# A change to a kernel

A Trainium2 kernel in Tile. Each change is traced through the code before it is run; then its result is given, and at the end why.

## The inputs

From the reference program:

~~~python
D_MODEL = 1024
BATCH = 1
SEQ = 512
DEPTH = 2
HEAD_DIM = 64
N_TOK_HEADS = 12
N_KV_HEADS = 3
GQA_GROUP = N_TOK_HEADS // N_KV_HEADS
N_MEM_HEADS = 4
N_MEM = 256
Q_W = N_TOK_HEADS * HEAD_DIM
KV_W = N_KV_HEADS * HEAD_DIM
QM_W = N_MEM_HEADS * HEAD_DIM
IN_W = Q_W + 2 * KV_W + QM_W
MIX_WIDTH = Q_W + QM_W
D_FF = -(-8 * D_MODEL // (3 * 256)) * 256
N_MIXERS = 3
BLOCK = 128
A_RADIUS = 128
C_GROUPS = ((128, 1), (512, 4), (2048, 16))
ROPE_THETA = 500000.0
ROPE_DIMS = HEAD_DIM // 4
AXIAL_THETA = 10000.0
GRID_W = 64
EPS = 1e-6
N_A = (DEPTH + 2) // N_MIXERS
N_B = (DEPTH + 1) // N_MIXERS
ATTN_SCALE = HEAD_DIM ** -0.5
kernel_name = 'hybrid_interleaved_window_axial_dilated_encoder'
_drawn_inputs = setup_inputs
def setup_inputs(seed: int = 0) -> dict:
    key = jax.random.key(seed)
    ks = jax.random.split(key, 14)
    nrm = jax.random.normal
    f32 = jnp.float32
    return {
        'x': nrm(ks[0], (BATCH, SEQ, D_MODEL), f32),
        'mem': nrm(ks[1], (BATCH, N_MEM, D_MODEL), f32),
        'mem_norm_g': 1.0 + 0.02 * nrm(ks[2], (D_MODEL,), f32),
        'w_in': nrm(ks[3], (DEPTH, D_MODEL, IN_W), f32) * D_MODEL ** -0.5,
        'w_mem_kv': nrm(ks[4], (DEPTH, D_MODEL, 2 * QM_W), f32) * D_MODEL ** -0.5,
        'w_o': nrm(ks[5], (DEPTH, MIX_WIDTH, D_MODEL), f32) * MIX_WIDTH ** -0.5,
        'g_mix_pre': 1.0 + 0.02 * nrm(ks[6], (DEPTH, D_MODEL), f32),
        'g_mix_post': 1.0 + 0.02 * nrm(ks[7], (DEPTH, D_MODEL), f32),
        'attn_sink': 0.5 * nrm(ks[8], (N_A, N_TOK_HEADS), f32),
        'qk_norm_g': 1.0 + 0.02 * nrm(ks[9], (N_B, 2, HEAD_DIM), f32),
        'w_gate_up': nrm(ks[10], (DEPTH, D_MODEL, 2 * D_FF), f32) * D_MODEL ** -0.5,
        'w_down': nrm(ks[11], (DEPTH, D_FF, D_MODEL), f32) * D_FF ** -0.5,
        'g_ffn_pre': 1.0 + 0.02 * nrm(ks[12], (DEPTH, D_MODEL), f32),
        'g_ffn_post': 1.0 + 0.02 * nrm(ks[13], (DEPTH, D_MODEL), f32),
    }
def setup_inputs(seed=0):
    import zlib
    import numpy as np
    out = dict(_drawn_inputs(seed))
    spreads = {}
    factors = {'mem_norm_g': 4.064,
     'attn_sink': 64.0,
     'qk_norm_g': 8.0,
     'g_ffn_pre': 2.764,
     'g_ffn_post': 3.769}
    for name, (base, spread) in spreads.items():
        noise = np.random.default_rng([zlib.crc32(name.encode()), seed]).standard_normal(out[name].shape)
        drawn = base * np.exp(spread * noise) if base else spread * noise
        out[name] = __import__('jax').numpy.asarray(drawn.astype(out[name].dtype))
    for name, factor in factors.items():
        out[name] = (out[name] * factor).astype(out[name].dtype)
    return out
~~~

## The kernel

This version passes the check below. Parts that the changes do not touch are left out, as marked.

~~~python
import bisect
import itertools
from contextlib import ExitStack
import numpy as np
import concourse.bass as bass
from concourse import mybir
F32 = mybir.dt.float32
F32R = mybir.dt.float32r
AF = mybir.ActivationFunctionType
OP = mybir.AluOpType
AX = mybir.AxisListType
P = 128
S = 512
NT = S // P
D = 1024
KD = D // P
DEPTH = 2
NH = 12
NG = 3
NMH = 4
HD = 64
NMEM = 256
DFF = 2816
NF = DFF // P
EPS = 1e-6
NPART = 2
WPART = 2
BIG = 1e37
LOTS = ((0, 8), (8, 14), (14, 22))
PACE = [{'lag': 1.692, 'vlag': 0.479, 'jstep': 0.213, 'kstep': 0.375, 'klag': 0.742, 'qoff': [0.212, 0.126, 0.099], 'qlag': 1.02, 'late': 0.252, 'moff': -0.235, 'mdur': 0.562, 'mlag': 0.697, 'kw': [1, 0, 2, 0], 'mw': [2, 1, 1, 0], 'qw': [1, 0, 0, 1, 3, 3, 3, 3], 'hoff': 1.262, 'ow': 10.288, 'ox': 14.385, 'od': 0.906, 'hstep': 0.872, 'hlag': 1.742, 'hjstep': 0.135, 'hvlag': 0.751, 'owm': [3, 3, 3, 3, 3, 2, 0, 1], 'q0step': 0.27, 'q0off': -0.032, 'q0lag': 0.919, 'm0off': -0.078, 'm0dur': 0.002, 'm0lead': 1.887, 'mlead': 1.201, 'qlead': 0.921, 'q0lead': 1.555, 'qstep': 1.002, 'tw': [0, 0, 0, 1, 0, 1, 0, 0], 'h2off': 0}, {'lag': 1.824, 'vlag': 0.535, 'jstep': 0.218, 'kstep': 0.777, 'klag': 1.715, 'qoff': [-0.027, -0.162, -0.027], 'qlag': 1.189, 'late': 2.15, 'moff': -0.088, 'mdur': 0.384, 'mlag': 1.205, 'kw': [0, 0, 0, 0], 'mw': [2, 2, 0, 3], 'qw': [1, 0, 0, 0, 0, 3, 1, 1], 'hoff': 0, 'ow': 12.899, 'ox': 15.498, 'od': 0.513, 'hstep': 0.946, 'hlag': 1.847, 'hjstep': 0.295, 'hvlag': 0.568, 'owm': [3, 3, 3, 0, 3, 2, 0, 3], 'q0step': 0.718, 'q0off': -0.018, 'q0lag': 1.136, 'm0off': -1.059, 'm0dur': 0.171, 'm0lead': 2.465, 'mlead': 3.162, 'qlead': 1.895, 'q0lead': 1.42, 'qstep': 0.998, 'tw': [0, 1, 2, 3, 1, 0, 1, 0], 'h2off': 0.016}]
def _unit_layout(w, k0, nk, c0, nc_):
    v = w[k0 * P:(k0 + nk) * P, c0:c0 + nc_].reshape(nk, P, nc_)
    return v.transpose(1, 0, 2).reshape(P, nk * nc_)
AXIAL = np.concatenate([np.arange(0, 16), np.arange(32, 48), np.arange(16, 32), np.arange(48, 64)])
def _pack(w_in, w_mem_kv, w_o, w_gate_up, w_down):
    wkv = np.empty((DEPTH, 4, P, 768), np.float32)
    wq = np.empty((DEPTH, 4, 2, P, 1024), np.float32)
    wm = np.empty((DEPTH, 4, P, 1024), np.float32)
    wo = np.empty((DEPTH, 2, KD // 2, P, 1024), np.float32)
    wgu = np.empty((DEPTH, NF, 2, P, 1024), np.float32)
    wd = np.empty((DEPTH, 2, NF // 2, P, 1024), np.float32)
    qk = NH * HD + NG * HD
    cols = (np.arange(0, qk, HD)[:, None] + AXIAL[None, :]).reshape(-1)
    w_in = w_in.copy()
# ... lines 45 to 61 left out
    return dict(wkv=wkv, wq=wq, wm=wm, wo=wo, wgu=wgu, wd=wd)
# ... lines 63 to 69 left out
    def tab(pos, n, theta):
        e = (np.arange(0, n, 2, dtype=np.float32) / np.float32(n)).astype(np.float64)
        inv = (np.float64(theta) ** -e).astype(np.float32)
        ang = (pos.astype(np.float32)[:, None] * inv[None, :]).astype(np.float64)
        return np.cos(ang).astype(np.float32), np.sin(ang).astype(np.float32)
# ... lines 75 to 83 left out
def _rows(ap, n):
    return bass.AP(tensor=ap.tensor, offset=ap.offset, ap=[[0, P], [1, n]])
class Forms:
    def __init__(self, trunk, keep, tmp, hp):
        self.tr, self.nc = trunk, trunk.nc
        two = lambda pool, k, tag: [pool.tile([P, k, 256], F32R, tag=f"{tag}{z}", name=tag, bufs=1) for z in range(2)]
        self.a1, self.a22, self.a21 = two(keep, KD, "a1"), two(keep, 4, "a22"), two(tmp, 4, "a21")
        self.as1 = tmp.tile([P, KD, 256], F32, tag="as1", name="as1", bufs=1)
        self.tmp, self.hp, self.s, self.left = tmp, hp, None, []
    def new_s(self):
        sf = [[self.hp.tile([P, 4, S], F32R, tag=f"h{q}{z}", name="sf", bufs=1) for z in range(2)] for q in range(2)]
        self.s = {n: [sf[i // 2][z][:, :, i % 2 * 256:i % 2 * 256 + 256] for z in range(2)]
                  for i, n in enumerate(("nS1", "S2", "S3", "S4"))}
    def plain(self, z, k, q):
        return self.a1[z][:, k] if q == 0 else (self.a21, self.a22)[k // 4][z][:, k % 4]
    def form(self, name, z, k):
        if name in ("A11", "A12"):
            return self.a1[z][:, k + 4 * (name == "A12")]
        return self.a22[z][:, k] if name == "A22" else self.s[name][z][:, k]
    def turn(self, t, h):
# ... lines 104 to 107 left out
        for b in range(2):
            tp = tr.ps.tile([P, 4, P], F32, tag="t", name="tp", bufs=2)
# ... lines 110 to 125 left out
    def finish(self):
        tr, v = self.tr, self.nc.vector
        for c, a21, s1 in self.left:
            s2, s3, s4 = [self.temp(f"s{i}") for i in (2, 3, 4)]
            v.scalar_tensor_tensor(s2, s1, -1.0, self.as1[:, :4, c], op0=OP.mult, op1=OP.subtract)
            v.tensor_sub(s3, self.as1[:, :4, c], a21)
            v.scalar_tensor_tensor(s4, s2, -1.0, self.as1[:, 4:, c], op0=OP.mult, op1=OP.subtract)
            for n, x in (("S2", s2), ("nS1", s1), ("S3", s3), ("S4", s4)):
                tr.split(self.s[n][0][:, :, c], self.s[n][1][:, :, c], x)
    def temp(self, tag, n=1):
        return self.tmp.tile([P, 4, P], F32, tag="t" + tag, name=tag, bufs=n)
class Trunk:
    def __init__(self, tc, a):
        self.tc, self.nc, self.a = tc, tc.nc, a
    def pool(self, stack, name, side="left", **kw):
        return stack.enter_context(self.tc.tile_pool(name=name, bufs=1, side=side, reuse_waits="tile", **kw))
    def psum(self, stack, name):
        return stack.enter_context(self.tc.tile_pool(name=name, bufs=1, space=bass.MemoryType.PSUM,
                                                      reuse_waits="tile"))
    def unit(self, src, side=0, pool=None, parts=1, put=None, x=0, dst=None, key=None):
        nc, n = self.nc, src.shape[-1]
        def load():
            raw = self.wraw.tile([P, 1024], F32, tag="raw", name="raw", bufs=3)
            hi, lo = [(pool or self.whl).tile([P, 1024], F32R, tag=z, name=f"w{z}", bufs=4) for z in ("hi", "lo")]
            nc.sync.dma_start(raw[:, :n], src)
            return raw, hi, lo
        def part(t, c0, c1):
            raw, hi, lo = t
            self.split(hi[:, c0:c1], lo[:, c0:c1], raw[:, c0:c1], side)
        if put is None:
            t = load()
            for z in range(parts):
                part(t, z * n // parts, (z + 1) * n // parts)
            return t[1:]
        box = []
        def first():
            box.append(load())
            dst[key] = box[0][1:]
            part(box[0], 0, n // NPART)
        put(x, first)
        for z in range(1, NPART):
            put(x + z / 4, lambda z=z: part(box[0], z * n // NPART, (z + 1) * n // NPART))
    def side(self, l, key, u):
        return PACE[l][key][u]
    def mm3(self, out, lh, ll, rh, rl, first, last):
        mm = self.nc.tensor.matmul
        mm(out, lh, rh, start=first, stop=False)
        mm(out, lh, rl, start=False, stop=False)
        mm(out, ll, rh, start=False, stop=last)
    def split(self, hi, lo, src, pool=0):
        nc = self.nc
        if pool & 2:
            nc.gpsimd.tensor_scalar(hi, src, 1.0, 1.0, op0=OP.mult, op1=OP.mult)
        else:
            nc.scalar.activation(hi, src, AF.Copy)
        if pool & 1:
            nc.gpsimd.tensor_tensor(lo, src, hi.bitcast(F32), op=OP.subtract)
        else:
            nc.vector.tensor_sub(lo, src, hi.bitcast(F32))
    def split_scaled(self, hi, lo, src, r):
        self.nc.scalar.activation(hi, src, AF.Copy, scale=r)
        self.nc.vector.scalar_tensor_tensor(lo, src, r, hi.bitcast(F32), op0=OP.mult, op1=OP.subtract)
    def rstd(self, r, ss, n):
        g = self.nc.gpsimd
        g.tensor_scalar(r, ss, 1.0 / n, EPS, op0=OP.mult, op1=OP.add)
        g.tensor_tensor(r, r, self.mhalf[:, :r.shape[1]], op=OP.pow)
    def mean_square(self, x, ss, scratch):
        self.nc.scalar.activation(scratch, x, AF.Square, scale=D ** -0.5, accum_out=ss)
    def first_half(self, ss):
        e = self.small.tile([P, 1], F32, tag="e", name="e", bufs=8)
        self.nc.gpsimd.tensor_scalar(e, ss, 1.0, EPS, op0=OP.mult, op1=OP.add)
        return e
    def rstd2(self, r, e, ss):
        g = self.nc.gpsimd
        g.tensor_tensor(r, e, ss, op=OP.add)
        g.tensor_tensor(r, r, self.mhalf[:, :1], op=OP.pow)
    def norm_pool(self, stack):
        self.npool = self.pool(stack, "norm", side="right")
    def gain(self, src, tag):
        g = self.npool.tile([P, D], F32, tag=tag, name="gain", bufs=1)
        self.nc.sync.dma_start(g, _rows(src, D))
        return g
    def pre_norm(self, xt, g, his, los, t, scratch, nq=4, rs=None, h=None, parts=1):
        nc = self.nc
        if h is None:
            h = self.hbuf.tile([P, D], F32, tag="h", name="h", bufs=2)
        ss = self.small.tile([P, 2], F32, tag="ss", name="ss", bufs=4)
        r = rs[:, t:t + 1] if rs is not None else self.small.tile([P, 1], F32, tag="r", name="r", bufs=4)
# ... lines 214 to 225 left out
        def turn():
            for b in range(2):
                tp = self.ps.tile([P, 4, P], F32, tag="t", name="tp", bufs=2)
                for k in range(4):
                    nc.tensor.transpose(tp[:, k], h[:, (4 * b + k) * P:(4 * b + k + 1) * P], self.ident)
                k0 = 4 * b
                sl = (slice(None), slice(k0 % nq, k0 % nq + 4), slice(t * P, (t + 1) * P))
                self.split(his[k0 // nq][sl], los[k0 // nq][sl], tp)
        return turn
    def scale_rows(self, rs):
        self.rs = rs
        self.rq = self.small.tile([P, NT], F32, tag="rq", name="rq", bufs=2)
        self.nc.gpsimd.tensor_scalar(self.rq, rs, -(HD ** -0.5), 1.0, op0=OP.mult, op1=OP.mult)
    def new_rs(self):
        return self.small.tile([P, NT], F32, tag="rs", name="rs", bufs=3)
    def bank(self):
        tag, bufs = (("acc", 2), ("acc", 2), ("s", 3), ("s", 3), ("s", 3), ("pv", 1))[self.nbank % 6]
        self.nbank += 1
        return self.ps.tile([P, 512], F32, tag=tag, name="ps", bufs=bufs)
    def new_hT(self):
        self.hT = [[self.hp.tile([P, 4, S], F32R, tag=f"h{q}{z}", name="hT", bufs=1) for q in range(2)]
                   for z in range(2)]
        return self.hT
    def ready(self, key):
        if key in self.late:
            self.late.pop(key)()
    def hslice(self, z, k, c0, c1):
        return self.hT[z][k // 4][:, k % 4, c0:c1]
    def mem_pieces(self, l, mk, put, x0, dx, lag, xw):
        w, ps = {}, []
        for u in range(4):
            self.unit(self.a["wm"][l, u], self.side(l, "mw", u), put=put, x=xw[u], dst=w, key=u)
        def prod(u, m):
            if u == 0:
                ps.append(self.ps.tile([P, 512], F32, tag="s", name="ps", bufs=3))
            for k in (2 * u, 2 * u + 1):
                ms = (slice(None), k, slice(m * P, (m + 1) * P))
                c = slice((k % 2) * 512, (k % 2) * 512 + 512)
                self.mm3(ps[m], self.mT[:, 0][ms], self.mT[:, 1][ms], w[u][0][:, c], w[u][1][:, c],
                         k == 0, k == KD - 1)
            if u < 3:
                return
            kv = ps[m].rearrange("p (z h d) -> p z h d", z=2, d=HD)
            k2 = self.core.tile([P, 4, 3 * HD], F32R, tag="q2", name="k2", bufs=3)
            r = self.rm[:, m:m + 1]
            self.split_scaled(k2[:, :, :HD], k2[:, :, HD:P], kv[:, 0], r)
            self.again(k2)
            self.split_scaled(mk["v"][:, m, :, :HD], mk["v"][:, m, :, HD:], kv[:, 1], r)
            put(x0[3] + dx[3] + m * dx[3] / 2 + lag, lambda: self.keys(k2, mk["a"], mk["b"], m, 4))
        for u in range(4):
            for m in range(2):
                put(x0[u] + m * dx[u] / 2, lambda u=u, m=m: prod(u, m))
    def again(self, k2):
        self.nc.gpsimd.tensor_scalar(k2[:, :, P:], k2[:, :, :HD].bitcast(F32), 1.0, 1.0, op0=OP.mult, op1=OP.mult)
    def keys(self, k2, ka, kb, t, n):
        nc = self.nc
        tp = self.ps.tile([P, 4, P], F32, tag="t", name="tp", bufs=2)
        for h in range(n):
            nc.tensor.transpose(tp[:, h].bitcast(F32R), k2[:, h, :P], self.identr)
        c = slice(t * P, (t + 1) * P)
        nc.scalar.activation(ka[:, :, c], tp[:, :n], AF.Copy)
        tp = self.ps.tile([P, 4, P], F32, tag="t", name="tp", bufs=2)
        for h in range(n):
            nc.tensor.transpose(tp[:, h].bitcast(F32R), k2[:, h, HD:], self.identr)
        nc.vector.tensor_copy(kb[:, :, c], tp[:, :n])
    def rope_a(self, x, t, n):
        v = self.nc.vector
        tmp = self.core.tile([P, 4, 16], F32, tag="rt", name="rt", bufs=2)
        cs, sn = self.ropet[:, 0, t], self.ropet[:, 1, t]
        v.tensor_mul(tmp[:, :n, 0:8], x[:, :n, 8:16], sn[:, None, 0:8].to_broadcast([P, n, 8]))
        v.tensor_mul(tmp[:, :n, 8:16], x[:, :n, 0:8], sn[:, None, 8:16].to_broadcast([P, n, 8]))
        v.tensor_mul(x[:, :n, 0:16], x[:, :n, 0:16], cs[:, None, :].to_broadcast([P, n, 16]))
        v.tensor_add(x[:, :n, 0:16], x[:, :n, 0:16], tmp[:, :n])
    def rope_b(self, x, t, n, z):
        nc = self.nc
        v = nc.vector
        sq = self.core.tile([P, 4, HD], F32, tag="rt", name="sq", bufs=2)
        ss = self.small.tile([P, 4], F32, tag="ss4", name="ss4", bufs=2)
        nc.scalar.activation(sq[:, :n], x[:, :n], AF.Square)
        v.tensor_reduce(ss[:, :n], sq[:, :n], axis=AX.X, op=OP.add)
        r = self.small.tile([P, 4], F32, tag=f"r4{z}", name="r4", bufs=2 if z else 12)
# ... lines 307 to 309 left out
        tmp = self.core.tile([P, 4, HD], F32, tag="rt", name="rt", bufs=2)
# ... lines 311 to 317 left out
    def rope(self, l, x, t, n, z):
        return self.rope_a(x, t, n) if l == 0 else self.rope_b(x, t, n, z)
    def kv_pieces(self, l):
        nc = self.nc
        self.ka = self.core.tile([P, NG, S], F32R, name="ka", tag="ka")
        self.kb = self.core.tile([P, NG, S], F32R, name="kb", tag="kb")
        self.vs = self.core.tile([P, NT, NG, P], F32R, name="vs", tag="vs")
        w = self.wkv if l == 0 else [self.unit(self.a["wkv"][l, u], side=self.side(l, "kw", u)) for u in range(4)]
        def prod(t, st, u):
            self.ready(t)
            if u == 0:
                st["ps"] = self.ps.tile([P, 512], F32, tag="acc", name="ps", bufs=2)
            ps = st["ps"]
            for k in (2 * u, 2 * u + 1):
                c = slice((k % 2) * 384, (k % 2) * 384 + 384)
                self.mm3(ps[:, :384], self.hslice(0, k, t * P, t * P + P), self.hslice(1, k, t * P, t * P + P),
                         w[u][0][:, c], w[u][1][:, c], k == 0, k == KD - 1)
            if u == 3:
                kv = ps[:, :384].rearrange("p (z h d) -> p z h d", z=2, d=HD)
                r = self.rs[:, t:t + 1]
                self.split_scaled(self.vs[:, t, :, :HD], self.vs[:, t, :, HD:], kv[:, 1], r)
                kx = self.core.tile([P, 4, HD], F32, tag="qx", name="kx", bufs=3)
                ins = nc.scalar.activation(kx[:, :NG], kv[:, 0], AF.Copy, scale=r).ins
                if l:
                    with self.tc.issue_after(ins):
                        z, ks = t // 2, slice(t % 2 * 4, t % 2 * 4 + 4)
                        nc.sync.dma_start(self.mT[:, z, ks].bitcast(F32), self.spill[:, z, ks])
                self.rope(l, kx, t, NG, 1)
                st["k2"] = self.core.tile([P, 4, 3 * HD], F32R, tag="q2", name="k2", bufs=3)
                self.split(st["k2"][:, :NG, :HD], st["k2"][:, :NG, HD:P], kx[:, :NG])
                self.again(st["k2"][:, :NG])
# ... lines 349 to 354 left out
    def q_pieces(self, l, c, qTs, put, x0, lead):
# ... lines 356 to 360 left out
        def prod(t, st, u):
            self.ready(t)
            if c not in qTs:
                qTs[c] = self.core.tile([P, 4, S], F32R, tag="qT", name="qT", bufs=2)
            if u == 0:
                st["ps"] = self.ps.tile([P, 512], F32, tag="acc", name="ps", bufs=2)
            ps = st["ps"]
            for k in (2 * u, 2 * u + 1):
                cs = slice((k % 4) * 256, (k % 4) * 256 + 256)
                self.mm3(ps[:, :256], self.hslice(0, k, t * P, t * P + P), self.hslice(1, k, t * P, t * P + P),
                         w[k // 4][0][:, cs], w[k // 4][1][:, cs], k == 0, k == KD - 1)
            if u == 3:
                qx = self.core.tile([P, 4, HD], F32, tag="qx", name="qx", bufs=3)
                q = ps[:, :256].rearrange("p (h d) -> p h d", d=HD)
                if l == 1 and c < 3:
                    nc.scalar.activation(qx, q, AF.Copy, scale=self.rs[:, t:t + 1])
                else:
                    nc.scalar.activation(qx, q, AF.Copy, scale=self.rq[:, t:t + 1])
                if c < 3:
                    self.rq4[c, t] = self.rope(l, qx, t, 4, 0)
                st["q2"] = self.core.tile([P, 4, 3 * HD], F32R, tag="q2", name="q2", bufs=3)
                self.split(st["q2"][:, :, :HD], st["q2"][:, :, HD:P], qx)
        def stage(t, st):
            if c:
                tp = self.ps.tile([P, 4, P], F32, tag="acc", name="tp", bufs=2)
            else:
                tp = self.ps.tile([P, 4, P], F32, tag="t", name="tp", bufs=2)
            for h in range(4):
                nc.tensor.transpose(tp[:, h].bitcast(F32R), st["q2"][:, h, :P], self.identr)
            nc.scalar.activation(qTs[c][:, :, t * P:(t + 1) * P], tp, AF.Copy)
        out = []
        for t in range(NT):
            st = {}
            out.append(([lambda t=t, st=st, u=u: prod(t, st, u) for u in range(4)],
                        lambda t=t, st=st: stage(t, st)))
        return out
    def score(self, hd, i):
        nc = self.nc
        nk, sink = hd["nk"], hd["sink"]
        if i == 0:
            hd["rng"] = [(max(0, z - 1), min(NT, z + 2)) if sink is not None else (0, nk) for z in range(NT)]
            hd["nm"] = self.small.tile([P, 4], F32, tag="nm", name="nm", bufs=4)
            hd["den"] = self.small.tile([P, 4], F32, tag="den", name="den", bufs=4)
# ... lines 404 to 407 left out
        s = self.ps.tile([P, 512], F32, tag="s", name="s", bufs=3)
# ... lines 409 to 411 left out
        p = self.core.tile([P, self.pbufs[0]], F32, tag="p", name="p", bufs=self.pbufs[1])
        src = s
        if sink is not None:
            off = (k0 - i + 1) * P
            nc.vector.tensor_tensor_reduce(p[:, :n], s[:, :n], self.mask[:, off:off + n], scale=1.0,
# ... lines 417 to 419 left out
        else:
            nc.vector.tensor_reduce(nm[:, i:i + 1], s[:, :n], axis=AX.X, op=OP.max if hd["norm"] else OP.min)
        bias, scale = nm[:, i:i + 1], -1.0
        if hd["norm"]:
            r = self.rq4[hd["hg"] // 4, i][:, hd["hg"] % 4:hd["hg"] % 4 + 1]
            bias, scale = self.small.tile([P, 1], F32, tag="nb", name="nb", bufs=6), r
            nc.vector.tensor_scalar(bias, nm[:, i:i + 1], r, -1.0, op0=OP.mult, op1=OP.mult)
        nc.scalar.activation(p[:, :n], src[:, :n], AF.Exp, bias=bias, scale=scale, accum_out=den[:, i:i + 1])
        hd["p"].append(p)
        if i == NT - 1:
            self.normalise(hd)
    def score_mem(self, hd, i):
        nc = self.nc
        if i == 0:
            hd["rng"] = [(0, 2)] * NT
            hd["nm"] = self.small.tile([P, 4], F32, tag="nm", name="nm", bufs=4)
            hd["den"] = self.small.tile([P, 4], F32, tag="den", name="den", bufs=4)
            hd["p"] = []
        nm, den = hd["nm"], hd["den"]
        s = self.ps.tile([P, 2, NMEM], F32, tag="s", name="s", bufs=3)
# ... lines 440 to 444 left out
        for z in range(2):
            p = self.core.tile([P, self.pbufs[0]], F32, tag="p", name="p", bufs=self.pbufs[1])
            nc.scalar.activation(p[:, :NMEM], s[:, z], AF.Exp, bias=nm[:, i + z:i + z + 1], scale=-1.0,
                                 accum_out=den[:, i + z:i + z + 1])
            hd["p"].append(p)
        if i == 2:
            self.normalise(hd)
    def normalise(self, hd):
        nc, sink, nm, den = self.nc, hd["sink"], hd["nm"], hd["den"]
        rd = self.small.tile([P, 4], F32, tag="rd", name="rd", bufs=4)
        if sink is not None:
            es = self.small.tile([P, 4], F32, tag="es", name="es", bufs=3)
            nc.scalar.activation(es, nm, AF.Exp, bias=self.sink[:, sink:sink + 1], scale=1.0)
            nc.vector.tensor_add(den, den, es)
        nc.vector.reciprocal(rd, den)
        for z, (k0, k1) in enumerate(hd["rng"]):
            n = (k1 - k0) * P
            self.pooled = nc.gpsimd.tensor_scalar(hd["p"][z][:, :n], hd["p"][z][:, :n], rd[:, z:z + 1], 1.0,
                                                  op0=OP.mult, op1=OP.mult)
    def turn(self, hd, j):
# ... lines 465 to 467 left out
        tp = self.ps.tile([P, 4, P], F32, tag="t", name="tp", bufs=2)
# ... lines 469 to 471 left out
        th = self.core.tile([P, 4, P], F32R, tag="th", name="th", bufs=4)
        tl = self.core.tile([P, 4, P], F32R, tag="tl", name="tl", bufs=4)
# ... lines 474 to 476 left out
    def value(self, hd, j):
        nc = self.nc
        if j == 0:
            hd["o"] = self.ps.tile([P, S], F32, tag="pv", name="o", bufs=1)
# ... lines 481 to 490 left out
        tmp = self.core.tile([P, S], F32, tag="tmp", name="tmp", bufs=2)
        nc.scalar.activation(tmp[here], o[there], AF.Copy)
        nc.vector.tensor_add(self.tok[here, hg // 2], o[here], tmp[here])
    def consts(self, glob, tmp):
        nc, a = self.nc, self.a
        self.ropet = glob.tile([P, 2, NT, 16], F32, name="ropet")
        nc.gpsimd.dma_start(self.ropet.rearrange("p a t d -> p (a t d)"), a["ropea"])
        self.sink = glob.tile([P, NH], F32, name="sink")
        self.nsink = glob.tile([P, NH], F32, name="nsink")
        nc.gpsimd.dma_start(self.sink, _rows(a["attn_sink"], NH))
        nc.gpsimd.tensor_scalar(self.nsink, self.sink, -1.0, 1.0, op0=OP.mult, op1=OP.mult)
        rt = tmp.tile([P, 2, NT, HD], F32, name="ropeb")
        nc.gpsimd.dma_start(rt.rearrange("p a t d -> p (a t d)"), a["ropeb"])
        g = tmp.tile([P, 2, HD], F32, name="qkg")
        nc.gpsimd.dma_start(g.rearrange("p z d -> p (z d)"), _rows(a["qk_norm_g"], 2 * HD))
        nc.gpsimd.tensor_scalar(g[:, 0], g[:, 0], HD ** -0.5, 1.0, op0=OP.mult, op1=OP.mult)
        self.gt = glob.tile([P, 2, 2, NT, HD], F32, name="gt")
# ... lines 508 to 513 left out
    def mixer(self, l, mkp, late, tokp):
        nc = self.nc
        pc = PACE[l]
        if l == 0:
            self.mask = self.core.tile([P, 3 * P], F32, name="mask", tag="mask")
# ... lines 519 to 521 left out
        self.rq4 = {}
        def put(x, f):
            bisect.insort(items, (x, next(count), f), key=lambda z: (-z[0], -z[1]))
        def lay(tiles, x0, dx, lag, due):
            for t, (prods, last) in enumerate(tiles):
                for u, f in enumerate(prods):
                    put(x0 + (t + u / len(prods)) * dx, f)
                put(min(x0 + (t + 1) * dx + lag, due(t) - 0.001), last)
        def keys():
            for m in range(2):
                self.ready(("m", m))
            mk.update({z: mkp.tile([P, NMH, NMEM], F32R, name=f"km{z}", tag=f"km{z}", bufs=1) for z in "ab"})
            mk["v"] = mkp.tile([P, 2, NMH, P], F32R, name="vm", tag="vm", bufs=1)
        def tok():
            if l == 0:
                nc.sync.dma_start(self.spill, self.mT.bitcast(F32))
            self.tok = tokp.tile([P, KD, S], F32, tag="tok", name="tok", bufs=1)
        def heads():
            for hg in range(NH + NMH):
                c, h = divmod(hg, 4)
                hd = dict(hg=hg, norm=l == 1 and c < 3, q=lambda c=c, h=h: qT[c][:, h], sink=hg if l == 0 and c < 3 else None)
                if c < 3:
                    hd.update(nk=NT, ka=lambda c=c: self.ka[:, c], kb=lambda c=c: self.kb[:, c],
                              v=lambda j, c=c: self.vs[:, j, c])
                else:
                    hd.update(nk=2, ka=lambda h=h: mk["a"][:, h], kb=lambda h=h: mk["b"][:, h],
                              v=lambda j, h=h: mk["v"][:, j, h])
                x0 = hg if c < 3 else NH + (hg - NH) * pc["hstep"]
                for i in range(0, NT, 1 if c < 3 else 2):
                    if c < 3:
                        put(x0 + i / 4, lambda hd=hd, i=i: self.score(hd, i))
                    else:
                        put(x0 + (i / 4 + pc["h2off"]) * pc["hstep"], lambda hd=hd, i=i: self.score_mem(hd, i))
                for j in range(hd["nk"]):
                    x = x0 + (pc["lag"] + j * pc["jstep"] if c < 3 else pc["hlag"] + j * pc["hjstep"])
                    put(x, lambda hd=hd, j=j: self.turn(hd, j))
                    put(x + pc["vlag" if c < 3 else "hvlag"], lambda hd=hd, j=j: self.value(hd, j))
# ... lines 559 to 561 left out
        self.late = late
        for z, key in enumerate(list(late)):
# ... lines 564 to 571 left out
        xw = [xm[0] - pc["m0lead"], xm[1] - pc["m0lead"] + 0.01, xm[2] - pc["mlead"], xm[3] - pc["mlead"] + 0.01]
# ... lines 573 to 577 left out
        xs = [max(2 * z + 1 + pc["lag"] + pc["vlag"] + 3 * pc["jstep"], 7 + 4 * pc["qstep"] + pc["qoff"][2] + pc["hoff"]) + 0.01
              for z in range(6)]
# ... lines 580 to 585 left out
    def post_norm(self, t, og, y, e, ss, gn, resid, dst, rs, h=None):
        nc = self.nc
        xt = self.npool.tile([P, D], F32, tag="x", name="xt", bufs=2)
        nc.sync.dma_start(xt, resid[t])
        r = self.small.tile([P, 1], F32, tag="ro", name="ro", bufs=4)
        self.rstd2(r, e, ss)
        for z in range(2):
            c = slice(512 * z, 512 * z + 512)
            nc.vector.scalar_tensor_tensor(y[:, c], og[z], r, xt[:, c], op0=OP.mult, op1=OP.add)
            if gn is None and t == NT - 1:
                nc.sync.dma_start(dst[t][:, c], y[:, c])
        if gn is not None or t < NT - 1:
            nc.sync.dma_start(dst[t], y)
        if gn is not None:
            return self.pre_norm(y, gn, self.hT and self.hT[0], self.hT and self.hT[1], t, xt, rs=rs, h=h)
    def junk(self):
        return self.npool.tile([P, 512], F32, tag="junk", name="junk", bufs=1)
    def prod(self, ps, get, nk, k, t, wu):
        c = slice((k % 2) * 512, (k % 2) * 512 + 512)
        self.mm3(ps, get(0, k, t), get(1, k, t), wu[0][:, c], wu[1][:, c], k == 0, k == nk - 1)
    def heads_out(self, l, put, xw, xs, x0, dx):
        self.nbank = 0
        self.wo, self.po, self.th = {}, [], {}
        for u in range(4):
            self.unit(self.a["wo"][l, 0, u], self.side(l, "owm", u), put=put, x=xw + u / 4, dst=self.wo, key=u)
        def part(k):
            if k % 4 == 0:
                self.th[k // 4] = [self.hp.tile([P, 4, S], F32R, tag=f"h{k // 4}{z}", name="th", bufs=1)
                                   for z in range(2)]
            self.split(self.th[k // 4][0][:, k % 4], self.th[k // 4][1][:, k % 4], self.tok[:, k],
                       self.side(l, "tw", k))
        def prod(k):
            if k == 0:
                self.po.extend(self.bank() for _ in range(2))
            for t in range(2):
                self.prod(self.po[t], self.heads, KD, k, t, self.wo[k // 2])
        for k in range(KD):
            put(xs[k], lambda k=k: part(k))
        for k in range(NH // 2):
            put(max(x0 + k * dx, xs[k] + 0.001), lambda k=k: prod(k))
    def heads(self, z, k, t):
        return self.th[k // 4][z][:, k % 4, t * P:(t + 1) * P]
    def mix_out(self, l, forms, resid, dst):
        a, nc = self.a, self.nc
        g, gn = self.gain(a["g_mix_post"][l], "gpost"), self.gain(a["g_ffn_pre"][l], "gpre")
        po = self.po + [self.bank() for _ in range(2)]
        w1 = []
        for u in range(4):
            for k in (2 * u, 2 * u + 1):
                for t in range(0 if k >= NH // 2 else 2, NT):
                    self.prod(po[t], self.heads, KD, k, t, self.wo[u])
            w1.append(self.unit(a["wo"][l, 1, u], parts=WPART, side=self.side(l, "owm", 4 + u)))
        ss, e, y = [], [], []
        for t in range(NT):
            ss.append(self.small.tile([P, 2], F32, tag="ss2", name="ss2", bufs=4))
            y.append(self.npool.tile([P, D], F32, tag=f"y{t}", name="y", bufs=1))
            self.mean_square(po[t], ss[t][:, 0:1], self.junk())
            e.append(self.first_half(ss[t][:, 0:1]))
            nc.vector.tensor_mul(y[t][:, :512], po[t], g[:, :512])
        late = {}
        for t in range(NT):
            ps = self.bank()
            for k in range(KD):
                if t == NT - 1 and k == KD // 2:
                    late.pop(1)()
                self.prod(ps, self.heads, KD, k, t, w1[k // 2])
            if t == 2:
                late.pop(0)()
            self.mean_square(ps, ss[t][:, 1:2], self.junk())
            nc.vector.tensor_mul(y[t][:, 512:], ps, g[:, 512:])
            h = self.npool.tile([P, D], F32, tag="h", name="h", bufs=2)
            self.post_norm(t, [y[t][:, 512 * z:512 * z + 512] for z in range(2)], y[t], e[t], ss[t][:, 1:2], gn, resid,
                           dst, None, h)
            late[t] = lambda t=t, h=h: forms.turn(t, h)
        return late
    def down(self, get, w, fs, c, o, head=None):
        nc = self.nc
        for h in range(2):
            ps = head["ps"] if h == 0 else [self.tagged(z) for z in ("s", "pv", "acc", "acc")]
            for u in range(len(fs) // 2):
                wu = head["w"] if (h, u) == (0, 0) else self.unit(w[h, fs[0] // 2 + u])
                for t in range(0 if h or u else 2, NT):
                    self.down_prod(ps[t], get, fs, u, t, wu)
# ... lines 669 to 674 left out
    def down_prod(self, ps, get, fs, u, t, wu):
        for z in range(2):
            k = 2 * u + z
            c = slice(z * 512, z * 512 + 512)
            self.mm3(ps, get(0, k, t), get(1, k, t), wu[0][:, c], wu[1][:, c], k == 0, k == len(fs) - 1)
    def tagged(self, tag):
        return self.ps.tile([P, 512], F32, tag=tag, name="ps", bufs={"acc": 2, "s": 3, "pv": 1, "t": 2}[tag])
    def ffn_out(self, get, w, fs, o, head, gpost, gpre, resid, dst, rs):
        nc = self.nc
        g = self.gain(gpost, "gpost")
        gn = self.gain(gpre, "gpre") if gpre is not None else None
        ss = self.small.tile([P, NT, 2], F32, tag="sso", name="sso", bufs=2)
        nu = len(fs) // 2
        def join(ps, t, h):
            c = slice(512 * h, 512 * h + 512)
            nc.vector.tensor_add(o[t][:, c], o[t][:, c], ps)
            self.mean_square(o[t][:, c], ss[:, t, h:h + 1], self.junk())
            if h == 0:
                e.append(self.first_half(ss[:, t, 0:1]))
            nc.vector.tensor_mul(o[t][:, c], o[t][:, c], g[:, c])
        e, ps = [], head["ps"]
        for u in range(nu):
            wu = head["w"] if u == 0 else self.unit(w[0, fs[0] // 2 + u])
            for t in range(0 if u else 2, NT):
                self.down_prod(ps[t], get, fs, u, t, wu)
        for t in range(NT):
            join(ps[t], t, 0)
        wu = [self.unit(w[1, fs[0] // 2 + u]) for u in range(nu)]
        if gn is not None:
            self.new_hT()
        late = {}
        for t in range(NT):
            ps = self.tagged(("s", "pv", "acc", "acc")[t])
            for u in range(nu):
                self.down_prod(ps, get, fs, u, t, wu[u])
            if gn is not None and t >= 2:
                late.pop(t - 2)()
            join(ps, t, 1)
            late[t] = self.post_norm(t, [o[t][:, 512 * z:512 * z + 512] for z in range(2)], o[t], e[t], ss[:, t, 1:2],
                                     gn, resid, dst, rs)
        if rs is not None:
            self.scale_rows(rs)
        return late
    def ffn(self, l, pools, forms, late, done):
        nc = self.nc
        f32r = lambda pool, shape, tag, n=1: pool.tile(shape, F32R, tag=tag, name=tag, bufs=n)
        F, o, gu, tmp = {}, [], pools["gu"], None
        w, raw, st = {}, {}, {}
        def units(f):
            w[f] = [self.unit(self.a["wgu"][l, f, b]) for b in range(2)]
        def plain(f, b, q, pg):
            c = slice(256 * q, 256 * q + 256)
            for k in range(KD):
                s = slice(k * P, (k + 1) * P)
                self.mm3(pg[b][:, c], w[f][b][0][:, s], w[f][b][1][:, s], forms.plain(0, k, q), forms.plain(1, k, q),
                         k == 0, k == KD - 1)
        def hidden(i):
            return [f32r(pools["f"], [P, S], f"f{z}{i}") for z in range(2)]
        def temp(tag, n=512):
            return tmp.tile([P, n], F32, tag=tag, name=tag, bufs=2 if n == 512 else 1)
        def act(f, pg):
            s = temp("s")
            nc.scalar.activation(s, pg[0], AF.Silu)
            nc.vector.tensor_mul(s, s, pg[1])
            F[f] = hidden(f)
            self.split(F[f][0], F[f][1], s)
        def pair(f, key, src, n=1024):
            hi, lo = [self.whl.tile([P, 1024], F32R, tag=z, name=f"w{z}", bufs=4) for z in ("hi", "lo")]
            self.split(hi[:, :n], lo[:, :n], src)
            st[f][key] = (hi, lo)
        def prep_a(f):
            st[f] = {}
            src = self.a["wgu"][l, f]
            ra = self.wraw.tile([P, 1024], F32, tag="raw", name="raw", bufs=3)
            nc.sync.dma_start(ra, src[0])
            raw[f] = ra
            pair(f, "a", ra)
        def load_b(f):
            src = self.a["wgu"][l, f]
            ru, rb = [gu.tile([P, 1024], F32, tag=z, name=z, bufs=2) for z in ("ru", "rb")]
            nc.sync.dma_start(rb, src[1])
            nc.vector.tensor_add(ru[:, :512], raw[f][:, :512], rb[:, :512])
            nc.vector.tensor_add(rb[:, :512], rb[:, :512], rb[:, 512:])
            st[f].update(ru=ru, rb=rb)
        def prep_c(f):
            ru, rb = st[f]["ru"], st[f]["rb"]
            nc.vector.tensor_add(ru[:, 512:], ru[:, :512], rb[:, 512:])
            pair(f, "c", ru)
        def prep_b(f):
            pair(f, "b", st[f]["rb"])
        def prep_d(f):
            nc.vector.tensor_add(raw[f][:, 512:], raw[f][:, 512:], st[f]["ru"][:, 512:])
            pair(f, "d", raw[f][:, 512:], 512)
        def seven(f, out, key, z, form, start):
            wh, wl = st[f][key]
            for k in range(4):
                s = slice((4 * z + k) * P, (4 * z + k + 1) * P)
                mm = nc.tensor.matmul
                rh, rl = forms.form(form, 0, k), forms.form(form, 1, k)
                mm(out, wh[:, s], rh, start=start and k == 0, stop=False, skip_group_check=True)
                mm(out, wl[:, s], rh, start=False, stop=False, skip_group_check=True)
                mm(out, wh[:, s], rl, start=False, stop=k == 3, skip_group_check=True)
        def copy(f, tag, src):
            st[f][tag] = temp(tag, 256)
            nc.scalar.activation(st[f][tag], src, AF.Copy)
        def p1(f):
            st[f]["x"] = self.tagged("s")[:, :256]
            seven(f, st[f]["x"], "a", 0, "A11", True)
            copy(f, "p1", st[f]["x"])
        def p2(f):
            z = self.tagged("acc")[:, :256]
            seven(f, z, "a", 1, "A12", True)
            s = st[f]["s"] = temp("s")
            nc.vector.tensor_add(s[:, :256], z, st[f]["p1"])
            nc.scalar.activation(s[:, :256], s[:, :256], AF.Silu)
# ... lines 790 to 841 left out
        o = [op.tile([P, D], F32, tag=f"o{t}", name="o", bufs=1) for t in range(NT)]
# ... lines 843 to 862 left out
            def first():
                head["w"] = self.unit(self.a["wd"][l][0, f0 // 2])
                head["ps"] = [self.tagged("acc"), self.tagged("acc")]
                self.down_prod(head["ps"][0], get, fs, 0, 0, head["w"])
            def second():
                self.down_prod(head["ps"][1], get, fs, 0, 1, head["w"])
                head["ps"] += [self.tagged("s"), self.tagged("s")]
# ... lines 870 to 876 left out
    def start(self, mkp):
        nc, a = self.nc, self.a
        late = {}
        with ExitStack() as st:
# ... lines 881 to 883 left out
            def rows(src, tag):
                xt = self.npool.tile([P, D], F32, tag=tag, name="xt", bufs=2)
                nc.sync.dma_start(xt, src)
                return xt
            def norm(xt, g, dst, t, r, h=None, parts=1):
                scr = tmp.tile([P, D], F32, tag="scr", name="scr", bufs=1)
                return self.pre_norm(xt, g, dst[0], dst[1], t, scr, nq=4 if h is None else KD, rs=r, h=h,
                                     parts=parts)
            xt = self.npool.tile([P, D], F32, tag="x", name="xt", bufs=2)
            g0 = self.npool.tile([P, D], F32, tag="gpre", name="gain", bufs=1)
# ... lines 894 to 904 left out
            for m in range(2):
                xt = rows(a["mem"][0, m * P:(m + 1) * P], "xy"[m])
                h = mkp.tile([P, D], F32, tag=("kma", "kmb")[m], name="mh", bufs=1)
                late["m", m] = norm(xt, gm, [[self.mT[:, 0]], [self.mT[:, 1]]], m, self.rm, h=h)
            self.consts(self.glob, tmp)
        return late
    def run(self):
        tc, nc, a = self.tc, self.nc, self.a
        with ExitStack() as top:
            top.enter_context(tc.manual_schedule(engines={mybir.EngineType.PE}))
            glob = self.glob = self.pool(top, "glob")
            self.small = self.pool(top, "small")
            self.wraw = self.pool(top, "wraw")
            self.whl = self.pool(top, "whl")
            self.ps, self.nbank = self.psum(top, "ps"), 0
            dram = top.enter_context(tc.tile_pool(name="dram", bufs=1, space=bass.MemoryType.DRAM))
            xs = [[dram.tile([P, D], F32, name=f"x{i}{t}", tag=f"x{i}{t}") for t in range(NT)] for i in range(3)]
            self.spill = dram.tile([P, 2, KD, NMEM], F32, name="smem", tag="smem")
            x0 = [a["x"][0, t * P:(t + 1) * P] for t in range(NT)]
            out = [a["out"][0, t * P:(t + 1) * P] for t in range(NT)]
            self.ident = glob.tile([P, P], F32, name="ident")
            nc.sync.dma_start(self.ident, a["ident"])
            self.identr = glob.tile([P, P], F32R, name="identr")
            nc.scalar.activation(self.identr, self.ident, AF.Copy)
            self.mhalf = glob.tile([P, 4], F32, name="mhalf")
# ... lines 930 to 936 left out
            for l in range(DEPTH):
# ... lines 938 to 942 left out
                self.mT = tokp.tile([P, 2, KD, NMEM], F32R, tag="tok", name="mT", bufs=1)
# ... lines 944 to 975 left out
def kernel(x, mem, mem_norm_g, w_in, w_mem_kv, w_o, g_mix_pre, g_mix_post, attn_sink,
# ... lines 977 to 989 left out
    for name, v in ins.items():
        arrays[f"in_{name}_dram"] = v
        aps[name] = nc.dram_tensor(f"in_{name}_dram", v.shape, mybir.dt.from_np(v.dtype), kind="ExternalInput").ap()
    aps["out"] = nc.dram_tensor("out_0_dram", (1, S, D), F32, kind="ExternalOutput").ap()
# ... lines 994 to 998 left out
~~~

## The check

Each version is built for the chip and then run in the instruction-level simulator with its race detector on. The run must end, and the outputs must be finite and agree with the reference within bounds. A version can fail by a data race, a semaphore race, a deadlock, NaN or inf, wrong values, a read of memory that it has not written, or a refusal by the build. The simulator fills memory that was never written with NaN and refuses most reads of bytes that still belong to an earlier tile. Tile gives a tile its slot at its first write; tiles of one tag take their slots in the order in which the code first writes them, while other ready work may be reordered; a deadlock over slots is found when the kernel is built. The race detector takes semaphore waits and drains, with what follows from them, as order. Queue order serves between TensorE's matmuls and transposes, except in the row-tile case below; on another engine it does not order a compute instruction's write after an earlier compute instruction's read, whatever the distance. It also counts as data races, when nothing orders them, two engines on one PSUM bank and 32-partition quadrant, reads included; two matmuls from different row tiles of one tiling mode into one bank and quadrant; and two Pool instructions in which different Q7 cores both read or both write the same 16 partitions, the cores being counted from each operand's start partition. A wait on an engine's compute instruction covers its earlier compute instructions. Most reads of SBUF or PSUM bytes last written under another tensor's name are refused, padding included.

## Change 1, to the kernel above

~~~diff
--- before.py
+++ after.py
@@ -26,8 +26,9 @@
 NPART = 2
 WPART = 2
 BIG = 1e37
+NFILL = 3
 LOTS = ((0, 8), (8, 14), (14, 22))
-PACE = [{'lag': 1.692, 'vlag': 0.479, 'jstep': 0.213, 'kstep': 0.375, 'klag': 0.742, 'qoff': [0.212, 0.126, 0.099], 'qlag': 1.02, 'late': 0.252, 'moff': -0.235, 'mdur': 0.562, 'mlag': 0.697, 'kw': [1, 0, 2, 0], 'mw': [2, 1, 1, 0], 'qw': [1, 0, 0, 1, 3, 3, 3, 3], 'hoff': 1.262, 'ow': 10.288, 'ox': 14.385, 'od': 0.906, 'hstep': 0.872, 'hlag': 1.742, 'hjstep': 0.135, 'hvlag': 0.751, 'owm': [3, 3, 3, 3, 3, 2, 0, 1], 'q0step': 0.27, 'q0off': -0.032, 'q0lag': 0.919, 'm0off': -0.078, 'm0dur': 0.002, 'm0lead': 1.887, 'mlead': 1.201, 'qlead': 0.921, 'q0lead': 1.555, 'qstep': 1.002, 'tw': [0, 0, 0, 1, 0, 1, 0, 0], 'h2off': 0}, {'lag': 1.824, 'vlag': 0.535, 'jstep': 0.218, 'kstep': 0.777, 'klag': 1.715, 'qoff': [-0.027, -0.162, -0.027], 'qlag': 1.189, 'late': 2.15, 'moff': -0.088, 'mdur': 0.384, 'mlag': 1.205, 'kw': [0, 0, 0, 0], 'mw': [2, 2, 0, 3], 'qw': [1, 0, 0, 0, 0, 3, 1, 1], 'hoff': 0, 'ow': 12.899, 'ox': 15.498, 'od': 0.513, 'hstep': 0.946, 'hlag': 1.847, 'hjstep': 0.295, 'hvlag': 0.568, 'owm': [3, 3, 3, 0, 3, 2, 0, 3], 'q0step': 0.718, 'q0off': -0.018, 'q0lag': 1.136, 'm0off': -1.059, 'm0dur': 0.171, 'm0lead': 2.465, 'mlead': 3.162, 'qlead': 1.895, 'q0lead': 1.42, 'qstep': 0.998, 'tw': [0, 1, 2, 3, 1, 0, 1, 0], 'h2off': 0.016}]
+PACE = [{'lag': 1.692, 'vlag': 0.479, 'jstep': 0.213, 'kstep': 0.375, 'klag': 0.742, 'qoff': [0.212, 0.126, 0.099], 'qlag': 1.02, 'late': 0.252, 'moff': -0.235, 'mdur': 0.562, 'mlag': 0.697, 'kw': [1, 0, 2, 0], 'mw': [2, 1, 1, 0], 'qw': [1, 0, 0, 1, 3, 3, 3, 3], 'hoff': 0, 'ow': [10.3, 10.8, 12.2, 13.2], 'ox': 11.4, 'od': 0.3, 'hstep': 0.872, 'hlag': 1.742, 'hjstep': 0.135, 'hvlag': 0.751, 'owm': [0, 0, 0, 0, 0, 0, 0, 0], 'q0step': 0.27, 'q0off': -0.032, 'q0lag': 0.919, 'm0off': -0.078, 'm0dur': 0.002, 'm0lead': 1.887, 'mlead': 1.201, 'qlead': 0.921, 'q0lead': 1.555, 'qstep': 1.002, 'tw': [0, 0, 0, 0, 0, 0, 0, 0], 'h2off': 0}, {'lag': 1.824, 'vlag': 0.535, 'jstep': 0.218, 'kstep': 0.777, 'klag': 1.715, 'qoff': [-0.027, -0.162, -0.027], 'qlag': 1.189, 'late': 2.15, 'moff': -0.088, 'mdur': 0.384, 'mlag': 1.205, 'kw': [0, 0, 0, 0], 'mw': [0, 0, 0, 0], 'qw': [0, 0, 0, 0, 0, 3, 1, 1], 'hoff': 0, 'ow': [10.2, 10.7, 12.2, 13.2], 'ox': 11.3, 'od': 0.3, 'hstep': 0.946, 'hlag': 1.847, 'hjstep': 0.295, 'hvlag': 0.568, 'owm': [0, 0, 0, 0, 0, 0, 0, 0], 'q0step': 0.718, 'q0off': -0.018, 'q0lag': 1.136, 'm0off': -1.059, 'm0dur': 0.171, 'm0lead': 2.465, 'mlead': 3.162, 'qlead': 1.895, 'q0lead': 1.42, 'qstep': 0.998, 'tw': [0, 0, 0, 0, 0, 0, 0, 0], 'h2off': 0.016}]
 def _unit_layout(w, k0, nk, c0, nc_):
     v = w[k0 * P:(k0 + nk) * P, c0:c0 + nc_].reshape(nk, P, nc_)
     return v.transpose(1, 0, 2).reshape(P, nk * nc_)
@@ -322,7 +323,7 @@
         self.ka = self.core.tile([P, NG, S], F32R, name="ka", tag="ka")
         self.kb = self.core.tile([P, NG, S], F32R, name="kb", tag="kb")
         self.vs = self.core.tile([P, NT, NG, P], F32R, name="vs", tag="vs")
-        w = self.wkv if l == 0 else [self.unit(self.a["wkv"][l, u], side=self.side(l, "kw", u)) for u in range(4)]
+        w = self.wkv
         def prod(t, st, u):
             self.ready(t)
             if u == 0:
@@ -607,32 +608,32 @@
         self.nbank = 0
         self.wo, self.po, self.th = {}, [], {}
         for u in range(4):
-            self.unit(self.a["wo"][l, 0, u], self.side(l, "owm", u), put=put, x=xw + u / 4, dst=self.wo, key=u)
+            self.unit(self.a["wo"][l, 0, u], self.side(l, "owm", u), put=put, x=xw[u], dst=self.wo, key=u)
         def part(k):
             if k % 4 == 0:
                 self.th[k // 4] = [self.hp.tile([P, 4, S], F32R, tag=f"h{k // 4}{z}", name="th", bufs=1)
                                    for z in range(2)]
             self.split(self.th[k // 4][0][:, k % 4], self.th[k // 4][1][:, k % 4], self.tok[:, k],
                        self.side(l, "tw", k))
-        def prod(k):
-            if k == 0:
-                self.po.extend(self.bank() for _ in range(2))
-            for t in range(2):
-                self.prod(self.po[t], self.heads, KD, k, t, self.wo[k // 2])
+        def prod(k, t):
+            if t == len(self.po):
+                self.po.append(self.bank())
+            self.prod(self.po[t], self.heads, KD, k, t, self.wo[k // 2])
         for k in range(KD):
-            put(xs[k], lambda k=k: part(k))
+            put(max(xs[k], x0 + (NFILL * k - 1.5) * dx) if k < NH // 2 else xs[k], lambda k=k: part(k))
         for k in range(NH // 2):
-            put(max(x0 + k * dx, xs[k] + 0.001), lambda k=k: prod(k))
+            for t in range(NFILL):
+                put(max(x0 + (NFILL * k + t) * dx, xs[k] + 0.001 * (t + 1)), lambda k=k, t=t: prod(k, t))
     def heads(self, z, k, t):
         return self.th[k // 4][z][:, k % 4, t * P:(t + 1) * P]
     def mix_out(self, l, forms, resid, dst):
         a, nc = self.a, self.nc
         g, gn = self.gain(a["g_mix_post"][l], "gpost"), self.gain(a["g_ffn_pre"][l], "gpre")
-        po = self.po + [self.bank() for _ in range(2)]
+        po = self.po + [self.bank() for _ in range(NT - NFILL)]
         w1 = []
         for u in range(4):
             for k in (2 * u, 2 * u + 1):
-                for t in range(0 if k >= NH // 2 else 2, NT):
+                for t in range(0 if k >= NH // 2 else NFILL, NT):
                     self.prod(po[t], self.heads, KD, k, t, self.wo[u])
             w1.append(self.unit(a["wo"][l, 1, u], parts=WPART, side=self.side(l, "owm", 4 + u)))
         ss, e, y = [], [], []
@@ -709,6 +710,8 @@
                 self.down_prod(ps, get, fs, u, t, wu[u])
             if gn is not None and t >= 2:
                 late.pop(t - 2)()
+            if gn is not None and t == NT - 1:
+                self.wkv = [self.unit(self.a["wkv"][1, u]) for u in range(4)]
             join(ps, t, 1)
             late[t] = self.post_norm(t, [o[t][:, 512 * z:512 * z + 512] for z in range(2)], o[t], e[t], ss[:, t, 1:2],
                                      gn, resid, dst, rs)
~~~

### Trace

1. Hunks in order.
 - Constants: `NFILL = 3` is new. In `PACE`, layer 0 gets `hoff` 1.262→0, `ow` scalar→list, `ox` 14.385→11.4, `od` 0.906→0.3. Layer 1 gets a list `ow`, `ox` 15.498→11.3, `od` 0.3. Several engine choices become 0.
 - `kv_pieces`: `w = self.wkv` for both layers (tags `hi`, `lo`, `raw`).
 - `heads_out`: `xw[u]`; `prod(k, t)` over three row blocks, so three PSUM banks instead of two; new positions for `part` and `prod`.
 - `mix_out`: one further bank instead of two, and `t` starting at `NFILL`.
 - `ffn_out`: prefetches the layer 1 `wkv` units at `t == NT - 1`.

2. Constants, list `ow`. `x=xw[u]` indexes four entries for `u` 0..3. The call to `heads_out` lies in left-out lines (580 to 585 or near), so whether it passes `pc["ow"]` unaltered is not visible. The `side` values are indices into lists of unchanged length, and 0 selects `nc.scalar.activation` and `nc.vector.tensor_sub`, both already used. ScalarE and VectorE both have SBUF access, so this part is legal.

3. `kv_pieces`: who writes `self.wkv` for layer 1? The new line in `ffn_out` is `self.wkv = [self.unit(self.a["wkv"][1, u]) for u in range(4)]`, under `gn is not None and t == NT - 1`. `gn` is set when `gpre is not None`, which suits the FFN followed by another layer. `unit` without `put` loads `raw[:, :768]` and splits all 768 columns. `prod` reads `c` = 0..383 and 384..767, so every byte read is written.

4. Slots for that prefetch. `hi` has 4 slots, and `wu` holds `nu` units; the last lot (14, 22) gives `nu` = 4. The new tiles come after `self.down_prod(ps, get, fs, u, t, wu[u])` for `t` = 3, the last reads of `wu`. Each old unit's release therefore depends only on matmuls earlier on PE. `late.pop(1)()` stands before the prefetch and uses tag `t`, and `join` needs only `ps`. In `ffn_out` no printed line after the prefetch takes a weight slot. This prefetch closes.

5. `mix_out` bank count. `nbank` is reset to 0 in `heads_out`. `po[0]`, `po[1]`, `po[2]` get `acc`, `acc`, `s`. `NT - NFILL` = 1 more gives `s` as `po[3]`. The second half's four calls get `s`, `pv`, `acc`, `acc`. The `s` tag then has three live tiles, equal to its 3 bufs, and the later `acc` calls follow the `tensor_mul` reads of `po[0]` and `po[1]`. Coverage of `k`: `heads_out` does `k` 0..5 for `t` 0..2; `mix_out` does `k` 0..5 for `t` = 3 and `k` 6, 7 for `t` 0..3. Each bank sees `k == 0` with start and `k == 7` with stop, exactly once. The sums are complete.

6. Is `po` filled in order? `if t == len(self.po): self.po.append(self.bank())`. For `k` = 0 in layer 0, `x` = max(11.4 + 0.3t, `xs[0]` + 0.001(t+1)). `xs[0]` = max(1 + 1.692 + 0.479 + 0.639, 7 + 4·1.002 + 0.099 + 0) + 0.01 = 11.117. So the positions are 11.4, 11.7, 12.0 and the appends run 0, 1, 2. The last trip, `k` = 5, has positions 15.9, 16.2, 16.5. A middle trip, `k` = 2, has 13.2, 13.5, 13.8.

7. `part` against the old contents of the `h` tags. `part(0)` sits at max(11.117, 11.4 − 0.45) = 11.117. Under the reading that the c = 3 query products start at 7 + `qoff[2]` with step `qstep` (the term inside `xs` is their end), the last product sits at 7.099 + 3.75·1.002 = 10.857, earlier than 11.117. Thus `hT` is read before `th` takes over. `part(4)` at 11.4 + 10.5·0.3 = 14.55 creates `th[1]`; `part(5)` is at 15.45. `xs` for 6 and 7 is left out; the last heads' values finish after about 15.4, so they plausibly follow `part(4)`.

8. Banks held while the mixer still runs. From 11.4 and 11.7, `po[0]` and `po[1]` occupy both `acc` slots (`bufs` 2). They are released only by `mean_square(po[t], ...)` and `tensor_mul(y[t][:, :512], po[t], ...)` in `mix_out`, after the remaining products. Does any item after 11.7 ask for `acc`? `score` and `score_mem` use `s` (two left), `turn` uses `t`, `value` uses `pv`, `keys` uses `t`. But `stage` in `q_pieces` says `if c: tp = self.ps.tile([P, 4, P], F32, tag="acc", name="tp", bufs=2)`.

9. Where do the `stage` items for c = 3 fall? `lay` puts them at `min(x0 + (t + 1) * dx + lag, due(t) - 0.001)`. With `x0` = 7.099, `dx` = 1.002, `lag` = `qlag` = 1.02: `t` = 0 at 9.121, `t` = 1 at 10.123, `t` = 2 at 11.125, `t` = 3 at 12.127. The cap `due(t)` is set in left-out lines. Its natural value is the first read of the memory queries: `score_mem` for head 12 begins at `NH` = 12 and its `i` = 2 item lies at 12 + 0.5·0.872 = 12.436. Even a cap of 12 leaves `t` = 3 at 11.999, past 11.4 and 11.7. In the earlier constants the first `prod` stood at 14.385, after this stage.

10. Following that item. `put` sorts so that the smaller position runs first, and PE is under `manual_schedule`, so its order is the written order. PE issues `prod(0, 0)` into the first `acc` slot and `prod(0, 1)` into the second. Then `stage(3)` needs a third `acc` tile whose first write is a PE transpose. Its slot comes free only when `po[0]` is read in `mix_out`. Those reads need the `k` = 6, 7 matmuls, which are later on PE than the blocked transpose. They also need `tok` from heads 12 to 15, whose scores read `qT[3]`, which the blocked `stage` fills. The cycle has no exit.

11. Layer 1 for comparison: products end at 7 − 0.027 + 3.992 = 10.965, plus `qlag` 1.189 is 12.154, against `ox` 11.3 and `xs[0]` 10.975. The same overlap appears there. It is not dependent on timing, since PE order and tag order are both fixed.

12. Weighing. The prefetch, the bank rotation of `mix_out` and the product coverage close on printed lines, and the `th` takeover likely closes under step 7's reading. The `acc` demand of the last c = 3 `stage` does not: both slots belong to open accumulation groups. The remaining doubt is the left-out placement of c = 3 and its `due`, though the `xs` expression and the `score_mem` positions point to it. The forecast is a slot deadlock found when the kernel is built.

Verdict before the run: it deadlocks (chance of passing: 17 in 100).

### Result

The version deadlocked.

~~~text
DeadlockException: Deadlock detected!
Tile tp_2257 (needed by I-2258, InstMatmult from kernel.py::390) is waiting for a slot of tag 'acc' of pool 'ps' (bufs=2); all of that tag's slots are held by ps_2180, ps_2199.
Tile whi_2634 (needed by I-2637, InstActivation from kernel.py::181) is waiting for a slot of tag 'hi' of pool 'whl' (bufs=4); all of that tag's slots are held by whi_2046, whi_2105, whi_2267, whi_2356.
Tile raw_2693 (needed by I-2696, InstDMACopy from kernel.py::151) is waiting for a slot of tag 'raw' (without tag= or offset=, a tile's tag is its name) of pool 'wraw' (bufs=3); all of that tag's slots are held by raw_2633, raw_2647, raw_2661.
If the tiles on a line above must be live at the same time, raise bufs= for their tag or give some of them another tag.
  line 997, in kernel: with _tile.TileContext(nc) as tc:
~~~

## Trying a fix

Step 10 found it: `tp_2257` is the tile of `stage` for c = 3, and `ps_2180`, `ps_2199` are `po[0]` and `po[1]`, holding both `acc` slots. The `hi` and `raw` waits likely follow, from `mix_out` units behind the stopped PE. This tile needs another tag.

~~~diff
--- before.py
+++ after.py
@@ -383,5 +383,5 @@
                 self.split(st["q2"][:, :, :HD], st["q2"][:, :, HD:P], qx)
         def stage(t, st):
-            if c:
+            if c in (1, 2):
                 tp = self.ps.tile([P, 4, P], F32, tag="acc", name="tp", bufs=2)
             else:
~~~

The c = 3 transposes take tag `t`, whose tiles are freed by copies, in both layers. With `vlag` 0.479 and 0.535 against `jstep` 0.213 and 0.218, at most three turned tiles await their values, under the four `th` slots, so `t` keeps moving. No PSUM is added and the early `ox` stays. The risk is a second wait that this one hid, over `s` with `po[2]` open or over `hi` in layer 1, where positions are left out. Chance of passing: 77 in 100.

The patched version passed the check.

The run confirms that no deadlock over slots is left in either layer and that the outputs agree; the patched version was not run on a chip. It cures the fault and keeps the early products and the `wkv` prefetch. By step 9's positions, which rest on left-out lines, only `t` = 3 had to move; the other c = 3 stages give up `acc` too and share tag `t` with `turn`. That wider choice was not tested separately.

## Why change 1 failed

The deciding rule is the message's: a tile cannot get its first write while other tiles hold all slots of its tag. PE runs in written order here, under `manual_schedule`, so a wait there blocks the matmuls that would end it. Before the change, `'ox': 14.385` and `15.498` put the groups after the last query stage, so `acc` was free for its transposes.

On a chip. The build stops while the instructions are being ordered, so no program exists and nothing reaches a chip.

The trace in hindsight. The forecast was right. Steps 8 to 10 decided it, and they hold. Step 2 misnames the `side` values: they are bit flags that `split` tests with `pool & 2` and `pool & 1`, not indices; what it says of the value 0 holds. Steps 7 and 9 rested on left-out lines for the start of the c = 3 pieces and for `due`; the ids, with the waiting tile numbered after both holders, support that placement for layer 0. Step 11's claim for layer 1 was not tested alone, since the patch moves the c = 3 stages of both layers. Step 4's finding on the prefetch of `wkv` agrees with the patched version, which keeps it and passed. Step 2's doubt about `ow` as a list settles, since ordering was reached.

To carry over. When accumulation groups are moved earlier into a stretch of other work, list every later tile of the same PSUM tag that PE must write before the groups' final matmuls, and count the slots at each position.
